# A change to a kernel

A Trainium2 kernel in raw Bass. Each change is traced through the code before it is run; then its result is given, and at the end why.

## The inputs

From the reference program:

~~~python
D_MODEL = 1024
BATCH = 1
SEQ = 512
DEPTH = 2
DEC_BATCH = 1
DEC_SEQ = 64
PAST_LEN = 256
CHUNK = 64
Q_BLOCK = 128
N_HEADS = 8
Q_LORA = 256
KV_LORA = 128
NOPE_DIM = 64
ROPE_DIM = 32
V_DIM = 64
QK_DIM = NOPE_DIM + ROPE_DIM
ATTN_W = N_HEADS * V_DIM
POOL_W = D_MODEL - ATTN_W
POOL_WINDOWS = (2, 4, 8, 16)
POOL_GROUPS = len(POOL_WINDOWS)
POOL_GC = POOL_W // POOL_GROUPS
POOL_HIST = max(POOL_WINDOWS) - 1
IN_W = Q_LORA + KV_LORA + ROPE_DIM + POOL_W
MIX_W = ATTN_W + POOL_W
D_FF = 128 * ((8 * D_MODEL // 3 + 127) // 128)
N_EXPERTS = 8
TOP_K = 2
D_EXPERT = D_FF // 2
N_DENSE = (DEPTH + 1) // 2
N_MOE = DEPTH // 2
ROPE_THETA = 10000.0
EPS = 1e-6
ATTN_SCALE = QK_DIM ** -0.5
NEG_INF = -1e30
kernel_name = 'hymba_mla_pool_stream_step'
~~~

The reference program's inputs, by name, type and shape:

~~~text
x_prompt: float32 [1, 512, 1024]
x_sample: float32 [1, 64, 1024]
c_prompt: float32 [1, 1024]
c_sample: float32 [1, 1024]
cache_ckv: float32 [2, 1, 256, 128]
cache_krope: float32 [2, 1, 256, 32]
state_pool: float32 [2, 1, 15, 512]
g_mix: float32 [2, 1024]
g_ffn: float32 [2, 1024]
w_ada: float32 [2, 1024, 6144]
b_ada: float32 [2, 6144]
w_in: float32 [2, 1024, 928]
g_q_lat: float32 [2, 256]
g_kv_lat: float32 [2, 128]
w_uq: float32 [2, 256, 768]
w_ukv: float32 [2, 128, 1024]
g_qn_nope: float32 [2, 64]
g_qn_rope: float32 [2, 32]
g_kn_nope: float32 [2, 64]
g_kn_rope: float32 [2, 32]
w_pool: float32 [2, 4, 128, 128]
pool_scale: float32 [2, 512]
w_out: float32 [2, 1024, 1024]
w_ffn_gate: float32 [1, 1024, 2816]
w_ffn_up: float32 [1, 1024, 2816]
w_ffn_down: float32 [1, 2816, 1024]
w_router: float32 [1, 1024, 8]
b_router: float32 [1, 8]
w_exp_gate: float32 [1, 8, 1024, 1408]
w_exp_up: float32 [1, 8, 1024, 1408]
w_exp_down: float32 [1, 8, 1408, 1024]
~~~

## The kernel

This version passes the check below. Parts that the changes do not touch are left out, as marked.

~~~python
from contextlib import ExitStack
import concourse.bass as bass
from concourse import mybir
ALU = mybir.AluOpType
ACT = mybir.ActivationFunctionType
F32 = mybir.dt.float32
U32 = mybir.dt.uint32
F32R = mybir.dt.float32r
AX = mybir.AxisListType
P = 128
D = 1024
KD = D // P
T_P, T_S = 512, 64
T = T_P + T_S
HALF = T // 2
DEPTH = 2
PAST = 256
CHUNK = 64
NH = 8
Q_LORA, KV_LORA = 256, 128
NOPE, ROPE, VD = 64, 32, 64
QK = NOPE + ROPE
LAT = Q_LORA + KV_LORA + ROPE
POOL_G = 4
HIST = 15
N_EXP = 8
F_EXP = 1408
KF = F_EXP // P
W_GU = F_EXP // 4
W_DN = D // 4
GRP_T = 3
# ... lines 32 to 41 left out
N_DENSE_PARTS = 2
EPS = 1e-6
SCALE = QK ** -0.5
NEG = -1e30
TILES = [(t * P, min(P, T - t * P)) for t in range((T + P - 1) // P)]
KEYS = T_P + PAST + T_S
KTILES = [(t * P, min(P, KEYS - t * P)) for t in range((KEYS + P - 1) // P)]
NT, NKT = len(TILES), len(KTILES)
EXT = HIST + T_P + HIST + T_S
S_AT = HIST + T_P
SLOTS = 5
SLOT = 2 * KF * P
ADA_W = 256
ADA_PARTS = KD // 2
ADA_JOBS = 6 * DEPTH
EXP_N = KF + KD // 2
UNITS = [(i, h) for i in range(NT) for h in range(NH)]
# ... lines 59 to 77 stand in the diff
        def sb(name, shape, dt=F32):
            return ctx.enter_context(nc.sbuf_tensor(name, shape, dt))
        def sem(name):
            return ctx.enter_context(nc.semaphore(name))
        PS = ctx.enter_context(nc.psum_tensor("PS", [P, 8, 512], F32))
        big = sb("big", [P, SLOTS * SLOT + KD * T])
        ring = big[:, 0:SLOTS * SLOT].rearrange("p (s n) -> p s n", s=SLOTS)
        x = sb("x", [P, KD, T])
        hT = big[:, SLOTS * SLOT:].rearrange("p (k t) -> p k t", k=KD)
        dT = hT[:, 4:8, :]
# ... lines 88 to 93 left out
        ident = sb("ident", [P, P])
        ones = sb("ones", [P, P])
        eps = sb("eps", [P, 1])
        cs = sb("cs", [P, 2, NT, ROPE])
        ptab = sb("ptab", [P, POOL_G, 16])
        gmix = sb("gmix", [P, DEPTH, 2, KD])
        glat = sb("glat", [P, DEPTH, 3])
        g96 = sb("g96", [QK, DEPTH, 2])
        grow = sb("grow", [P, DEPTH, 2, ROPE])
        pscale = sb("pscale", [P, DEPTH, POOL_G])
        wr = sb("wr", [P, KD, N_EXP])
# ... lines 105 to 109 left out
        iota8 = sb("iota8", [P, N_EXP])
# ... lines 111 to 123 left out
        before = sb("before", [P, P])
# ... lines 125 to 128 left out
        zeros = sb("zeros", [P, D // 8])
        mixer_only = ctx.enter_context(ExitStack())
        def msb(name, shape, dt=F32):
            return mixer_only.enter_context(nc.sbuf_tensor(name, shape, dt))
        work = msb("work", [P, NH * (T + KEYS) + NKT * 512])
# ... lines 134 to 139 stand in the diff
        win = msb("win", [P, 2, EXT])
        rstd = msb("rstd", [P, T])
        tok = msb("tok", [P, 2, NH * QK])
        sq = msb("sq", [P, 2, NH * QK])
        ropeA = msb("ropeA", [P, NH, ROPE])
        ropeB = msb("ropeB", [P, NH, ROPE])
        ropeX = msb("ropeX", [P, NH, ROPE])
        kr = msb("kr", [P, NKT, ROPE])
# ... lines 148 to 156 left out
        bada = msb("bada", [P, DEPTH, 48])
        wpool = msb("wpool", [P, POOL_G * P])
# ... lines 159 to 178 left out
        rows4 = rest[:, 0:4 * D].rearrange("p (t n) -> p t n", t=4)
        hg = rest[:, GRP_T * F_EXP:GRP_T * (F_EXP + D)].rearrange("p (t n) -> p t n", t=GRP_T)
        const_in, x_in = sem("const_in"), sem("x_in")
        past_in = sem("past_in")
        out_sem = sem("stored")
        slot_full = [sem(f"slot_full{i}") for i in range(SLOTS)]
        setup = sem("setup")
# ... lines 186 to 191 stand in the diff
        rinv_done, rb_done = sem("rinv_done"), sem("rb_done")
        h_prompt, h_sample = sem("h_prompt"), sem("h_sample")
        z_done, z_stat, zn_done, lat_T, lat_done = sem("z_done"), sem("z_stat"), sem("zn_done"), sem("lat_T"), sem("lat_done")
        kr_done = sem("kr_done")
        u_done, u_copied, win_done, d_done, pool_done, pool_copied = (
            sem("u_done"), sem("u_copied"), sem("win_done"), sem("d_done"), sem("pool_done"), sem("pool_copied"))
        qk_done, qk_sq, qk_sum, qk_rms, qk_norm, krc_done, qk_T, qk_copied = (
            sem("qk_done"), sem("qk_sq"), sem("qk_sum"), sem("qk_rms"), sem("qk_norm"), sem("krc_done"), sem("qk_T"), sem("qk_copied"))
        v_copied = sem("v_copied")
        s_done, max_done, exp_done, pT_done, pT_copied, pv_done, o_scaled, o_T, o_copied = (
            sem("s_done"), sem("max_done"), sem("exp_done"), sem("pT_done"), sem("pT_copied"), sem("pv_done"), sem("o_scaled"),
            sem("o_T"), sem("o_copied"))
        mask_in = sem("mask_in")
        y_done, x_done = sem("y_done"), sem("x_done")
        silu_done, mid_done, acc_done = (
            sem("silu_done"), sem("mid_done"), sem("acc_done"))
        h_split_hi, h_split_lo, dw_split_hi, dw_split_lo, mid_split_hi, mid_split_lo, dense_unit = (
            sem("h_split_hi"), sem("h_split_lo"), sem("dw_split_hi"), sem("dw_split_lo"), sem("mid_split_hi"), sem("mid_split_lo"),
            sem("dense_unit"))
# ... lines 211 to 225 left out
        y_dst = nc.dram_tensor("y_slots", ((N_LIST - 1) * GRP, D), F32, kind="Internal").ap()
# ... lines 227 to 235 left out
        def dense_half(u):
            if u < 2 * KF:
                return u // 2, u % 2 * D, D
            m, j = (u - 2 * KF) // 2, u % 2
            return KF + m // 2, (m % 2) * KF * P + j * 6 * P, (KF - 6 if j else 6) * P
        def half(m, j):
            if m < 8:
# ... lines 243 to 251 stand in the diff
                self.eng, self.s, self.n = eng, s, 0
            def step(self, ins):
                ins.then_inc(self.s, 1)
# ... lines 255 to 258 left out
        def _(sp):
            def ffn_release(e, c):
                return dw_split_lo, e * DENSE_UNITS + (2 * c + 2 if c < KF else 2 * KF + 4 * (c - KF) + 4)
            def released(kind, n):
                if kind == "ada":
                    return ada_done, n + 1
# ... lines 265 to 271 stand in the diff
                    return ffn_release(n // EXP_N, n % EXP_N)
                return y_done, KD * n + 2 * int(kind[1]) + 2
            def fill(kind, n, src, width):
                if PREVIOUS[kind, n] is not None:
                    sp.wait_ge(*released(*PREVIOUS[kind, n]))
                s_ = SLOT_OF[kind, n]
                sp.dma_start(ring[:, s_, 0:width], src).then_inc(slot_full[s_], 16)
# ... lines 279 to 286 stand in the diff
            def store_caches(l):
                sp.wait_ge(lat_done, NT * (l + 1))
                sp.dma_start(o["ckv"][l, :, 0:T_P], ckvT[:, 0:T_P]).then_inc(out_sem, 16)
                sp.dma_start(o["ckv"][l, :, T_P:T], ckvT[:, T_P + PAST:KEYS]).then_inc(out_sem, 16)
                sp.wait_ge(kr_done, NT * (l + 1))
                sp.dma_start(o["krope"][l, :, 0:4, :], kr[:, 0:4, :]).then_inc(out_sem, 16)
                sp.dma_start(o["krope"][l, 0:T_S, 4, :], kr[0:T_S, NKT - 1, :]).then_inc(out_sem, 16)
                sp.wait_ge(u_copied, POOL_G * 3 * (l + 1))
                sp.dma_start(o["pool"][l, :, :, 0, :], uE[:, :, S_AT - HIST:S_AT]).then_inc(out_sem, 16)
                sp.dma_start(o["pool"][l, :, :, 1, :], uE[:, :, EXT - HIST:EXT]).then_inc(out_sem, 16)
            sp.dma_start(cT[:], d["c"]).then_inc(c_in, 16)
# ... lines 298 to 306 stand in the diff
                sp.dma_start(g96[0:NOPE, l, :], d["g_nope"][l]).then_inc(const_in, 16)
                for j in range(2):
                    sp.dma_start(grow[:, l, j, :], d["g_rope"][l, j].partition_broadcast(P)).then_inc(const_in, 16)
            sp.dma_start(br[:], d["b_router"].partition_broadcast(P)).then_inc(const_in, 16)
            sp.dma_start(wpool[:], d["w_pool"][0]).then_inc(const_in, 16)
            for j in range(2):
                sp.dma_start(kr[:, 4 + j, :], d["krope"][0, j]).then_inc(past_in, 16)
# ... lines 314 to 327 stand in the diff
            for e in range(N_DENSE_PARTS):
                for c in range(EXP_N):
                    fill("dense", e * EXP_N + c, d["w_gu"][e, c] if c < KF else d["w_dn"][e, c - KF], 2 * D if c < KF else SLOT)
            fill_projections(1)
            sp.wait_ge(acc_done, KD * N_DENSE_PARTS + 1)
            sp.wait_ge(qk_copied, 2 * QKT)
            sp.wait_ge(out_sem, 16 * 6)
            for b in range(2):
                sp.dma_start(kr[:, 4 + b, :], d["krope"][1, b]).then_inc(past_in, 16)
            sp.dma_start(ckvT[:, T_P:T_P + PAST], d["ckv"][1]).then_inc(past_in, 16)
            sp.dma_start(work[QK:QKM, 0:NH * (T + KEYS)], d["chunk_mask"]).then_inc(mask_in, 16)
            sp.dma_start(wpool[:], d["w_pool"][1]).then_inc(wpool_in, 16)
            sp.wait_ge(d_done, 4)
            sp.dma_start(uE[:, :, S_AT:S_AT + HIST], d["hist"][1]).then_inc(past_in, 16)
# ... lines 342 to 379 left out
        def _(pe):
            def have(kind, n):
                pe.wait_ge(slot_full[SLOT_OF[kind, n]], 16 * FILL_OF[kind, n])
                return SLOT_OF[kind, n]
# ... lines 384 to 414 left out
            def ada_here(l, stage, i):
                if l == 0:
                    for kind, n in ADA_AT.get((stage, i), ()):
                        if kind == "chunk":
                            ada_chunk(n)
                        else:
                            ada_turn(n)
            def mixer(l):
                def latents(t):
                    at, n = TILES[t]
                    if at + n > T_P:
                        pe.wait_ge(h_sample, KD * (2 * l + 1))
                    if t >= 2:
# ... lines 428 to 436 stand in the diff
                    mm.then_inc(z_done, 1)
                def latents_turn(t):
# ... lines 439 to 442 left out
                    for b in range(3):
                        mm = pe.transpose(PS[:, 2 + t % 2, b * P:b * P + n], tok[0:n, t % 2, b * P:(b + 1) * P], ident[0:n, 0:n])
                    mm.then_inc(lat_T, 1)
                for t in range(NT):
# ... lines 447 to 466 stand in the diff
                pe.wait_ge(lat_done, NT * (l + 1))
                pe.wait_ge(kr_done, NT * (l + 1))
# ... lines 469 to 476 stand in the diff
                            pe.wait_ge(v_copied, NKT * l + j - NT - 1)
                    if j < NT:
                        at, n = TILES[j]
                        for h in range(2):
                            for k in range(2):
                                mm = pe.matmul(PS[0:n, b0 + h, 0:384], qlT[:, k, at:at + n], wq[:, k, h * 384:(h + 1) * 384],
                                               start=(k == 0), stop=(k == 1))
                    else:
                        at, n = KTILES[j - NT]
                        for h in range(2):
                            mm = pe.matmul(PS[0:n, b0 + h, :], ckvT[:, at:at + n], wk[:, h * 512:(h + 1) * 512], start=True, stop=True)
                    mm.then_inc(qk_done, 1)
                def heads_turn(j):
                    at, n = TILES[j] if j < NT else KTILES[j - NT]
                    pe.wait_ge(qk_norm, QKT * l + j + 1)
                    if j >= NT:
# ... lines 493 to 527 stand in the diff
                def scores(u):
                    i, h = UNITS[u]
                    at, n = TILES[i]
                    k0, nk = (0, at + P) if i < 4 else (T_P, PAST + T_S)
                    if u >= S_BUF:
                        pe.wait_ge(exp_done, U * l + u - S_BUF + 1)
# ... lines 534 to 536 left out
                def probs_turn(u):
                    i, h = UNITS[u]
                    n = TILES[i][1]
                    pe.wait_ge(exp_done, U * l + u + 1)
                    if u >= P_BUF:
                        pe.wait_ge(pT_copied, U * l + u - P_BUF + 1)
# ... lines 543 to 545 left out
                def values(u):
# ... lines 547 to 549 left out
                    if h == 0 and i >= 2:
                        pe.wait_ge(o_copied, NT * l + i - 1)
# ... lines 552 to 562 left out
                for u in range(U + 3):
                    if u < U:
                        scores(u)
                    if 2 <= u < U + 2:
                        probs_turn(u - 2)
                    if u >= 3:
                        values(u - 3)
# ... lines 570 to 585 stand in the diff
                    for u in range(DENSE_UNITS):
                        pe.wait_ge(dw_split_lo, e * DENSE_UNITS + u + 1)
# ... lines 588 to 731 left out
        def _(act):
# ... lines 733 to 750 left out
            def norm(n):
                l, which = n // 2, n % 2
                if which == 1:
                    squares(n)
                act.wait_ge(ms_done, n + 1)
                act.activation(rms[:, 0, :], PS[0:NORM_T, 6, 0:NORM_N], ACT.Sqrt, bias=eps[0:NORM_T, :], scale=1.0 / D).then_inc(rms_done, 1)
                act.wait_ge(mod_done, 6 * l + 3 * which + 2)
                act.wait_ge(amod_done, n + 1)
                for k in range(KD):
                    act.wait_ge(hn_done, KD * n + k + 1)
                    act.activation(hT[:, k, 0:T_P], hT[:, k, 0:T_P], ACT.Identity, bias=mod[:, l, 24 * which + k, 0:1],
                                   scale=amod[:, l, which, k, 0:1]).then_inc(h_prompt, 1)
            def ada_rows(job):
                act.wait_ge(ada_done, ADA_PARTS * (job + 1))
                if job:
                    act.wait_ge(modT_done, job)
                act.copy(modrow[:], PS[:, 7, 0:ADA_W]).then_inc(row_done, 1)
            def ada_here(l, stage, i):
                if l == 0:
                    for kind, n in ADA_AT.get((stage, i), ()):
                        if kind == "chunk" and n % ADA_PARTS == ADA_PARTS - 1:
                            ada_rows(n // ADA_PARTS)
            def mixer(l):
                for t, (at, n) in enumerate(TILES):
                    act.wait_ge(z_done, NT * l + t + 1)
                    if t >= 2 or l > 0:
                        act.wait_ge(kr_done, NT * l + t - 1)
                    b = t % 2
                    for j, (c0, w) in enumerate(((0, Q_LORA), (Q_LORA, KV_LORA), (Q_LORA + KV_LORA, ROPE))):
                        chain.step(act.activation(sq[0:n, b, c0:c0 + w], PS[0:n, b, c0:c0 + w], ACT.Square,
                                                  scale=float(w) ** -0.5, accum_out=stat[0:n, b, j:j + 1]))
                    chain.sync()
# ... lines 783 to 800 stand in the diff
                    act.wait_ge(qk_done, QKT * l + j + 1)
                    if j >= 2:
                        act.wait_ge(qk_sum, QKT * l + j - 1)
                    if j < NT:
                        act.activation(sq[0:n, j % 2, :].rearrange("p (h n) -> p h n", h=2), PS[0:n, b0:b0 + 2, 0:384],
                                       ACT.Square).then_inc(qk_sq, 1)
                    else:
                        act.activation(sq[0:n, j % 2, 0:512], PS[0:n, b0, :], ACT.Square).then_inc(qk_sq, 1)
                        act.copy(V[0:n, j - NT, :], PS[0:n, b0 + 1, :]).then_inc(v_copied, 1)
                    act.wait_ge(qk_sum, QKT * l + j + 1)
                    chain.step(act.activation(rst[0:n, j % 2, 0:8], stat[0:n, j % 2, 0:8], ACT.Sqrt, bias=eps[0:n, :], scale=1.0 / NOPE))
                    act.activation(rst[0:n, j % 2, 8:16], stat[0:n, j % 2, 8:16], ACT.Sqrt, bias=eps[0:n, :],
# ... lines 813 to 824 stand in the diff
                    at, n = TILES[i]
                    act.wait_ge(o_T, NT * l + i + 1)
                    act.copy(hT[:, 0:4, at:at + n], PS[:, O_BANK[i % 2], :].rearrange("p (b t) -> p b t", b=4)[:, :, 0:n]).then_inc(o_copied, 1)
                for u in range(U):
                    i, h = UNITS[u]
                    at, n = TILES[i]
                    nk = at + P if i < 4 else PAST + T_S
                    act.wait_ge(max_done, U * l + u + 1)
                    if u >= S_BUF:
                        act.wait_ge(pT_done, U * l + u - S_BUF + 1)
                    if h == 0 and i >= 2:
                        act.wait_ge(o_scaled, NT * l + i - 1)
                    act.activation(prob[0:n, u % S_BUF, 0:nk], PS[0:n, u % S_BUF, 0:nk], ACT.Exp, bias=nmax[0:n, u % S_BUF:u % S_BUF + 1],
                                   accum_out=psumr[0:n, i % 2, h:h + 1]).then_inc(exp_done, 1)
# ... lines 839 to 844 stand in the diff
                kat = at if t < 4 else T_P + PAST
                act.wait_ge(lat_T, NT * l + t + 1)
                for b in range(2):
                    chain.step(act.activation(qlT[:, b, at:at + n], PS[:, 2 + t % 2, b * P:b * P + n], ACT.Copy, scale=glat[:, l, b:b + 1]))
                if l == 1 and t == 0:
                    act.wait_ge(out_sem, 16 * 6)
                act.activation(ckvT[:, kat:kat + n], PS[:, 2 + t % 2, 2 * P:2 * P + n], ACT.Copy, scale=glat[:, l, 2:3]).then_inc(lat_done, 1)
            def heads_out(l, j):
                at, n = TILES[j] if j < NT else KTILES[j - NT]
# ... lines 854 to 860 stand in the diff
                act.wait_ge(h_prompt, KD * (2 * l + 2))
                for k in range(KD):
                    act.wait_ge(h_sample, KD * (2 * l + 1) + k + 1)
                    act.copy(h_hi[:, k, :], hT[:, k, :]).then_inc(h_split_hi, 1)
                act.wait_ge(out_sem, 16 * 6)
                with act.Fori(0, N_DENSE_PARTS) as e:
                    def split(u):
                        c, a, w = dense_half(u)
                        s_ = SLOT_OF["dense", c]
                        act.wait_ge(slot_full[s_], (e * (EXP_N // SLOTS) + FILL_OF["dense", c]) * 16)
                        act.wait_ge(dense_unit, e * DENSE_UNITS + u + 1)
                        act.copy(dw_hi[:, u % 2, 0:w], ring[:, s_, a:a + w]).then_inc(dw_split_hi, 1)
                    split(0)
                    for u in range(DENSE_UNITS):
                        if u + 1 < DENSE_UNITS:
                            split(u + 1)
                        if u < 2 * KF and u % 2 == 1:
                            c, b0 = u // 2, 4 * (u // 2 % 2)
# ... lines 879 to 937 left out
            def experts():
                for u in range(3):
                    split_unit(0, u)
                for t, (at, n) in enumerate(TILES):
# ... lines 942 to 944 left out
                    b0 = 2 + 2 * (t % 2)
                    act.copy(rows4[0:n, t % 2, :].rearrange("p (b n) -> p b n", b=2), PS[0:n, b0:b0 + 2, :]).then_inc(rows_copied, 1)
# ... lines 947 to 956 left out
            act.activation(scT[:, :, 0:2], cT[:], ACT.Silu).then_inc(silu_c, 1)
            act.wait_ge(setup, 1)
# ... lines 959 to 968 stand in the diff
        @block.vector
        def _(dve):
# ... lines 971 to 983 left out
            def norm(n):
                dve.wait_ge(rms_done, n + 1)
                dve.reciprocal(rms[:, 1, :], rms[:, 0, :]).then_inc(rinv_done, 1)
                dve.wait_ge(rb_done, n + 1)
                for k in range(KD):
                    dve.tensor_tensor(hT[:, k, :].rearrange("p (h t) -> p h t", h=2), x[:, k, :].rearrange("p (h t) -> p h t", h=2),
                                      PS[:, 6:8, 0:HALF], ALU.mult).then_inc(hn_done, 1)
# ... lines 991 to 1002 left out
            def ada_here(l, stage, i):
                if l == 0:
                    for kind, n in ADA_AT.get((stage, i), ()):
                        if kind == "turn":
                            modulation(n)
# ... lines 1008 to 1013 left out
            def rotate(dst, src, tab, t, n, heads):
# ... lines 1015 to 1018 left out
                chain.step(dve.tensor_tensor(A, src, cos, ALU.mult))
                chain.step(dve.tensor_tensor(B[:, :, 0:hr], src[:, :, hr:ROPE], sin[:, :, 0:hr], ALU.mult))
                chain.step(dve.tensor_tensor(B[:, :, hr:ROPE], src[:, :, 0:hr], sin[:, :, hr:ROPE], ALU.mult))
# ... lines 1022 to 1028 stand in the diff
                    chain.step(dve.reciprocal(rst[0:n, b, 0:3], rst[0:n, b, 0:3]))
                    chain.sync()
                    if t >= 2:
                        dve.wait_ge(lat_T, NT * l + t - 1)
                    chain.step(dve.tensor_scalar(tok[0:n, b, 0:Q_LORA], PS[0:n, b, 0:Q_LORA], rst[0:n, b, 0:1], None, ALU.mult))
                    dve.tensor_scalar(tok[0:n, b, Q_LORA:Q_LORA + KV_LORA], PS[0:n, b, Q_LORA:Q_LORA + KV_LORA], rst[0:n, b, 1:2],
                                      None, ALU.mult).then_inc(zn_done, 1)
# ... lines 1036 to 1048 stand in the diff
                    dve.wait_ge(win_done, POOL_G * l + b + 1)
                    s = win[:, b % 2, :]
                    chain.step(dve.scalar_tensor_tensor(out=dT[:, b, 0:T_P], in0=s[:, HIST:S_AT], scalar=1.0 / w, in1=uE[:, b, HIST:S_AT],
                                                        op0=ALU.mult, op1=ALU.subtract))
                    dve.scalar_tensor_tensor(out=dT[:, b, T_P:T], in0=s[:, S_AT + HIST:EXT], scalar=1.0 / w, in1=uE[:, b, S_AT + HIST:EXT],
                                             op0=ALU.mult, op1=ALU.subtract).then_inc(d_done, 1)
                for j in range(QKT):
                    n = TILES[j][1] if j < NT else KTILES[j - NT][1]
                    b, b0 = j % 2, Q_BANK[j % 2]
                    dve.wait_ge(qk_sq, QKT * l + j + 1)
                    if j >= 2:
                        dve.wait_ge(qk_T, 2 * (QKT * l + j - 1))
                    if j < NT:
                        heads = sq[0:n, b, :].rearrange("p (h c) -> p h c", h=NH)
                        chain.step(dve.tensor_reduce(stat[0:n, b, 0:8], heads[:, :, 0:NOPE], AX.X, ALU.add))
                        dve.tensor_reduce(stat[0:n, b, 8:16], heads[:, :, NOPE:QK], AX.X, ALU.add).then_inc(qk_sum, 1)
# ... lines 1065 to 1072 left out
                    if j < NT:
                        for g in range(2):
                            src = PS[0:n, b0 + g, 0:384].rearrange("p (h c) -> p h c", h=4)
# ... lines 1076 to 1086 left out
                U = len(UNITS)
# ... lines 1088 to 1094 left out
                def copy_probs(u):
# ... lines 1096 to 1100 left out
                    src, dst = PS[:, S_BUF + u % P_BUF, :], probT[:, u % P_BUF, :]
                    if i < 4:
                        w = (i + 1) * P
                        dve.tensor_copy(dst[:, 0:w], src[:, 0:w]).then_inc(pT_copied, 1)
                    else:
                        v = lambda b, n_, lo, hi: b[0:n_, lo * P:hi * P].rearrange("p (b t) -> p b t", t=P)[:, :, 0:n]
                        chain.step(dve.tensor_copy(v(dst, P, 0, 2), v(src, P, 0, 2)))
                        dve.tensor_copy(v(dst, T_S, 2, 3), v(src, T_S, 2, 3)).then_inc(pT_copied, 1)
                def outputs_scale(i):
                    n = TILES[i][1]
                    dve.wait_ge(exp_done, U * l + NH * (i + 1))
                    chain.step(dve.reciprocal(rinv[0:n, :], psumr[0:n, i % 2, :]))
                    chain.sync()
                    dve.wait_ge(pv_done, U * l + NH * (i + 1))
                    if i >= 1:
                        dve.wait_ge(o_T, NT * l + i)
                    dve.tensor_tensor(otok[0:n, :].rearrange("p (h v) -> p h v", h=NH), PS[0:n, O_BANK[i % 2], :].rearrange("p (h v) -> p h v", h=NH),
                                      rinv[0:n, :].unsqueeze(2).to_broadcast([n, NH, VD]), ALU.mult).then_inc(o_scaled, 1)
                for u in range(U + 3):
                    if u < U:
                        largest(u)
                    if 2 <= u < U + 2:
# ... lines 1123 to 1128 stand in the diff
                    dve.wait_ge(y_done, KD * l + m + 1)
                    add_gated(2 * (m % 3), l, m, 16, x_done)
                    if m:
# ... lines 1132 to 1276 left out
            def ffn(l):
# ... lines 1278 to 1280 left out
                with dve.Fori(0, N_DENSE_PARTS) as e:
# ... lines 1282 to 1284 left out
                        dve.tensor_tensor(dw_lo[:, u % 2, 0:w], ring[:, SLOT_OF["dense", c], a:a + w], dw_hi[:, u % 2, 0:w].bitcast(F32),
                                          ALU.subtract).then_inc(dw_split_lo, 1)
                    split(0)
                    for u in range(DENSE_UNITS + 1):
                        turned = 2 <= u <= 2 * KF and u % 2 == 0
                        if turned:
                            c, b0 = u // 2 - 1, 4 * ((u // 2 - 1) % 2)
                            dve.wait_ge(silu_done, e * KF + c + 1)
                            dve.wait_ge(dense_unit, e * DENSE_UNITS + 2 * c + 4)
                            dve.tensor_tensor(mid[:, c % 2, :].rearrange("p (h t) -> p h t", h=2), sg[:, c % 2, :].rearrange("p (h t) -> p h t", h=2),
                                              PS[:, b0 + 2:b0 + 4, 0:HALF], ALU.mult).then_inc(mid_done, 1)
# ... lines 1296 to 1307 left out
                dve.memset(uE[:, :, 0:HIST], 0.0).then_inc(setup, 1)
            dve.memset(scT[:], 0.0).then_inc(c_cleared, 1)
            dve.memset(ones[:], 1.0).then_inc(acc_done, 1)
# ... lines 1311 to 1326 stand in the diff
        @block.gpsimd
        def _(pool):
            chain = Chain(pool, pool_chain)
            def tables(l):
                if l:
                    pool.wait_ge(qk_norm, QKT)
                hr = ROPE // 2
                for j, tab in enumerate((qtab, ktab)):
                    for half, lo, hi in ((0, 0, ROPE), (1, 0, hr), (1, hr, ROPE)):
                        ga, gb = (lo, hi) if half == 0 else (hr - lo, hr - lo + hr)
                        pool.tensor_tensor(tab[:, half, :, lo:hi], cs[:, half, :, lo:hi],
                                           grow[:, l, j, ga:gb].unsqueeze(1).to_broadcast([P, NT, hi - lo]), ALU.mult).then_inc(tab_done, 1)
            def norm(n):
                l, which = n // 2, n % 2
                pool.wait_ge(mod_done, 6 * l + 3 * which + 2)
                pool.wait_ge(amod_done, n + 1)
                for k in range(KD):
                    pool.wait_ge(hn_done, KD * n + k + 1)
                    pool.tensor_scalar(hT[:, k, T_P:T], hT[:, k, T_P:T], amod[:, l, which, k, 1:2], mod[:, l, 24 * which + k, 1:2],
                                       ALU.mult, ALU.add).then_inc(h_sample, 1)
            def windows(l):
                pool.wait_ge(setup, l + 1)
                pool.wait_ge(past_in, 64 * (l + 1))
                for b in range(POOL_G):
                    pool.wait_ge(u_copied, 3 * (POOL_G * l + b + 1))
                    if b >= 1 or l:
                        pool.wait_ge(d_done, POOL_G * l + b)
                    src = uE[:, b, :]
                    for i in range(b + 1):
                        dst = win[:, (b + b - i) % 2, :]
# ... lines 1357 to 1360 left out
                        src = dst
                    pool.tensor_tensor(src[:, HIST:HIST + 16], src[:, HIST:HIST + 16], ptab[:, b, :], ALU.mult).then_inc(win_done, 1)
            def rope_keys(l):
                for j in range(NKT):
                    n = KTILES[j][1]
                    jj = j + NT
                    pool.wait_ge(qk_T, 2 * (QKT * l + jj - 1))
                    rows = tok[0:n, jj % 2, :].rearrange("p (h c) -> p h c", h=NH)
                    pool.tensor_copy(rows[:, :, NOPE:QK], kr[0:n, j:j + 1, :].to_broadcast([n, NH, ROPE])).then_inc(krc_done, 1)
            pool.memset(zeros[:], 0.0).then_inc(zero_set, 1)
# ... lines 1371 to 1382 stand in the diff
            pool.wait_ge(pos_done, 1)
            for k in range(2):
                for t, (at, n) in enumerate(TILES):
# ... lines 1386 to 1400 left out
            with pool.Fori(0, pool.value_load(tab[0:1, 13:14], min_val=N_EXP, max_val=N_EXP + MAX_OVER)) as i:
                pool.wait_ge(g_T, (i + 1) * GRP_T)
                n = gather(i + 1)
                dst = y_dst.rearrange("(g t p) n -> g p t n", t=GRP_T, p=P)[bass.ds(i, 1)].rearrange("a p t n -> (a p) t n")
# ... lines 1405 to 1419 left out
def constants():
# ... lines 1421 to 1425 left out
    cs = np.stack([np.concatenate([c, c], 1), np.concatenate([-s, s], 1)]).astype(np.float32)
    cs = cs.reshape(2, NT, P, ROPE).transpose(2, 0, 1, 3)
    ptab = np.ones((P, POOL_G, 16), np.float32)
# ... lines 1429 to 1431 left out
    iota8 = np.tile(np.arange(N_EXP, dtype=np.float32), (P, 1))
    p = np.arange(P)
    before = (p[:, None] < p[None, :]).astype(np.float32)
# ... lines 1435 to 1444 left out
def kernel(**inp):
# ... lines 1446 to 1453 left out
    w_lat = w_in[..., :LAT].transpose(0, 2, 1, 3)
# ... lines 1455 to 1511 left out
~~~

## The check

Each version is built for the chip and then run in the instruction-level simulator with its race detector on. The run must end, and the outputs must be finite and agree with the reference within bounds. A version can fail by a data race, a semaphore race, a deadlock, NaN or inf, wrong values, a read of memory that it has not written, or a refusal by the build. The simulator fills memory that was never written with NaN and refuses most reads of bytes that still belong to an earlier tile.

## Change 1, to the kernel above

~~~diff
--- before.py
+++ after.py
@@ -59,19 +59,24 @@
 MASKS = T_P // P
 QKM = QK + MASKS
 S_BUF, P_BUF = 3, 2
-CHUNKS = [("ada", n, n % SLOTS) for n in range(2 * ADA_PARTS)]
-CHUNKS += [("t0", 0, 3), ("t1", 0, 4), ("u0", 0, 0), ("u1", 0, 1), ("q", 0, 2)]
-CHUNKS += [("ada", n, (3, 4, 0, 1)[n % 4]) for n in range(2 * ADA_PARTS, ADA_JOBS * ADA_PARTS)]
-CHUNKS += [("o0", 0, 2), ("o1", 0, 3), ("o2", 0, 4), ("o3", 0, 0)]
-CHUNKS += [("dense", e * EXP_N + c, (c + 1) % SLOTS) for e in range(N_DENSE_PARTS) for c in range(EXP_N)]
-CHUNKS += [("t0", 1, 1), ("t1", 1, 2), ("u0", 1, 3), ("u1", 1, 4), ("q", 1, 0), ("o0", 1, 1), ("o1", 1, 2), ("o2", 1, 3), ("o3", 1, 4)]
+def ada_slot(n):
+    return n % SLOTS if n < 2 * ADA_PARTS else 1 + n % (2 if n < 20 else 3 if n < 30 else 4)
+CHUNKS = [("ada", n, ada_slot(n)) for n in range(2 * ADA_PARTS)]
+CHUNKS += [("u0", 0, 3), ("u1", 0, 4), ("q", 0, 0)]
+CHUNKS += [("ada", n, ada_slot(n)) for n in range(2 * ADA_PARTS, ADA_JOBS * ADA_PARTS)]
+CHUNKS += [("o0", 0, 0), ("o1", 0, 1), ("o2", 0, 2), ("o3", 0, 3)]
+CHUNKS += [("dense", e * EXP_N + c, (c + 4) % SLOTS) for e in range(N_DENSE_PARTS) for c in range(EXP_N)]
+CHUNKS += [("t0", 1, 4), ("t1", 1, 0), ("u0", 1, 1), ("u1", 1, 2), ("q", 1, 3), ("o0", 1, 4), ("o1", 1, 0), ("o2", 1, 1), ("o3", 1, 2)]
 SLOT_OF = {(kind, n): s for kind, n, s in CHUNKS}
 FILL_OF = {(kind, n): [x[2] for x in CHUNKS[:i + 1]].count(s) for i, (kind, n, s) in enumerate(CHUNKS)}
 PREVIOUS = {(kind, n): next(((k, m) for k, m, r in reversed(CHUNKS[:i]) if r == s), None) for i, (kind, n, s) in enumerate(CHUNKS)}
 EVENTS = [e for n in range(2 * ADA_PARTS, ADA_JOBS * ADA_PARTS)
           for e in ([("chunk", n), ("turn", n // ADA_PARTS)] if n % ADA_PARTS == ADA_PARTS - 1 else [("chunk", n)])]
-STEPS = [("u", 2), ("u", 2), ("u", 3)] + [("q", j) for j in range(NT + NKT)]
-STEPS += [("a", u) for u in range(len(UNITS)) if u % 8 < 7]
+STEPS = [("t", t) for t in range(1, NT)] + [("q", j // 2) for j in range(2 * (NT + NKT))]
+STEPS += [("a", u) for u in range(len(UNITS)) if u % 8 < 5]
+U_AT = {j: i for i, j in enumerate((0, 1, 3, 4, 6, 7, 9, 10))}
+U_COPIES = (1, 2, 1, 2, 1, 2, 1, 2)
+DIFF_AT = {u: b for b, u in enumerate((8, 14, 20, 26))}
 ADA_AT = {step: [e for e, at in zip(EVENTS, STEPS) if at == step] for step in STEPS}
 def build(nc, d, o):
     with ExitStack() as ctx:
@@ -134,6 +139,7 @@
         qT = work[0:QKM, 0:NH * T].rearrange("p (h t) -> p h t", h=NH)
         kT = work[0:QKM, NH * T:NH * (T + KEYS)].rearrange("p (h t) -> p h t", h=NH)
         V = work[:, NH * (T + KEYS):].rearrange("p (t n) -> p t n", t=NKT)
+        w_lat = work[:, NH * (T + KEYS):NH * (T + KEYS) + KD * LAT]
         qlT = msb("qlT", [P, 2, T])
         ckvT = msb("ckvT", [P, KEYS])
         uE = msb("uE", [P, POOL_G, EXT])
@@ -186,6 +192,7 @@
         gains_set = sem("gains_set")
         silu_c = sem("silu_c")
         ada_done, row_done, modT_done, mod_done, amod_done = sem("ada_done"), sem("row_done"), sem("modT_done"), sem("mod_done"), sem("amod_done")
+        lat_in, mod_in = sem("lat_in"), sem("mod_in")
         c_in, c_cleared, wpool_in = sem("c_in"), sem("c_cleared"), sem("wpool_in")
         tab_done = sem("tab_done")
         squared, ssum_done, ms_done, rms_done, hn_done = sem("squared"), sem("ssum_done"), sem("ms_done"), sem("rms_done"), sem("hn_done")
@@ -243,9 +250,9 @@
                 return j * 4 * W_GU, 4 * W_GU
             return j * 6 * W_DN, (6 - j) * W_DN
         ROUNDS = [0, 1, 2, 2 + N_DENSE_PARTS, 3 + N_DENSE_PARTS]
-        U_BANK, Q_BANK, O_BANK = (4, 0, 4, 0), (2, 0), (5, 6)
+        U_BANK, Q_BANK, O_BANK, POOL_BANK = 6, (2, 0), (5, 6), (1, 2, 0, 7)
         QKT = NT + NKT
-        CONSTS = 19
+        CONSTS = 17
         block = ctx.enter_context(nc.Block())
         class Chain:
             def __init__(self, eng, s):
@@ -265,7 +272,7 @@
                 if kind in ("t0", "t1"):
                     return z_done, NT * (n + 1)
                 if kind in ("u0", "u1"):
-                    return u_done, POOL_G * n + 2 * int(kind[1]) + 2
+                    return u_done, 2 * POOL_G * n + 4 * int(kind[1]) + 4
                 if kind == "q":
                     return qk_done, QKT * (n + 1)
                 if kind == "dense":
@@ -279,8 +286,9 @@
             def fill_ada(n):
                 fill("ada", n, d["ada"][n // ADA_PARTS, n % ADA_PARTS], 2 * D)
             def fill_projections(l):
-                fill("t0", l, d["w_t0"][l], 4 * LAT)
-                fill("t1", l, d["w_t1"][l], 4 * LAT)
+                if l:
+                    fill("t0", l, d["w_t0"][l], 4 * LAT)
+                    fill("t1", l, d["w_t1"][l], 4 * LAT)
                 fill("u0", l, d["w_u"][l, 0], 2 * D)
                 fill("u1", l, d["w_u"][l, 1], 2 * D)
                 fill("q", l, d["w_q"][l], 2 * NH * QK + 2 * 512)
@@ -298,9 +306,14 @@
             sp.dma_start(ident[:], d["ident"]).then_inc(c_in, 16)
             for n in range(SLOTS):
                 fill_ada(n)
+            for dst, src in ((bada, "b_ada"), (gmix, "g_norm")):
+                sp.dma_start(dst[:], d[src]).then_inc(mod_in, 16)
             sp.dma_start(x[:], d["x"]).then_inc(x_in, 16)
-            for dst, src in ((cs, "cs"), (ptab, "ptab"), (bada, "b_ada"), (gmix, "g_norm"),
-                             (glat, "g_lat"), (pscale, "pool_scale"), (wr, "w_router"), (iota8, "iota8"),
+            for n in range(SLOTS, 2 * ADA_PARTS):
+                fill_ada(n)
+            for q in range(2):
+                sp.dma_start(w_lat[:, 4 * LAT * q:4 * LAT * (q + 1)], d[f"w_t{q}"][0]).then_inc(lat_in, 16)
+            for dst, src in ((cs, "cs"), (ptab, "ptab"), (glat, "g_lat"), (pscale, "pool_scale"), (wr, "w_router"), (iota8, "iota8"),
                              (before, "before"), (econst, "econst"), (tok_id, "tok_id")):
                 sp.dma_start(dst[:], d[src]).then_inc(const_in, 16)
             for l in range(DEPTH):
@@ -314,14 +327,11 @@
             sp.dma_start(ckvT[:, T_P:T_P + PAST], d["ckv"][0]).then_inc(past_in, 16)
             sp.dma_start(uE[:, :, S_AT:S_AT + HIST], d["hist"][0]).then_inc(past_in, 16)
             sp.dma_start(work[QK:QKM, 0:NH * (T + KEYS)], d["chunk_mask"]).then_inc(mask_in, 16)
-            for n in range(SLOTS, 2 * ADA_PARTS):
-                fill_ada(n)
             fill_projections(0)
             for n in range(2 * ADA_PARTS, ADA_JOBS * ADA_PARTS):
                 fill_ada(n)
-                if n == 2 * ADA_PARTS + 3:
+                if n == ADA_AT["a", 2][0][1] + 3:
                     store_caches(0)
-                if n == ADA_AT["a", 0][0][1] + 3:
                     fill("o0", 0, d["w_o"][0, 0], 2 * D)
             for j in range(1, 4):
                 fill(f"o{j}", 0, d["w_o"][0, j], 2 * D)
@@ -428,9 +438,12 @@
                         pe.wait_ge(kr_done, NT * l + t - 1)
                     for k in range(KD):
                         kind = f"t{k // 4}"
-                        w = ring[:, SLOT_OF[kind, l], (k % 4) * LAT:(k % 4 + 1) * LAT]
+                        w = ring[:, SLOT_OF[kind, l], (k % 4) * LAT:(k % 4 + 1) * LAT] if l else w_lat[:, k * LAT:(k + 1) * LAT]
                         if t == 0 and k % 4 == 0:
-                            have(kind, l)
+                            if l:
+                                have(kind, l)
+                            else:
+                                pe.wait_ge(lat_in, 16 * (k // 4 + 1))
                         if t == 0:
                             pe.wait_ge(h_prompt, KD * 2 * l + k + 1)
                         mm = pe.matmul(PS[0:n, t % 2, 0:LAT], hT[:, k, at:at + n], w, start=(k == 0), stop=(k == KD - 1))
@@ -447,20 +460,19 @@
                     latents(t)
                     if t >= 1:
                         latents_turn(t - 1)
+                    ada_here(l, "t", t)
                 latents_turn(NT - 1)
                 pe.wait_ge(hn_done, KD * (2 * l + 1))
-                for b in range(POOL_G):
+                def pool_rows(i):
+                    b, h = i // 2, i % 2
                     s = have(f"u{b // 2}", l)
-                    if b == 1:
-                        pe.wait_ge(kr_done, NT * (l + 1))
-                    if b >= 2:
-                        pe.wait_ge(u_copied, 3 * (POOL_G * l + b - 1))
-                    for h in range(2):
-                        for k in range(KD):
-                            mm = pe.matmul(PS[:, U_BANK[b] + h, 0:HALF], ring[:, s, (b % 2) * D + k * P:(b % 2) * D + (k + 1) * P],
-                                           hT[:, k, h * HALF:(h + 1) * HALF], start=(k == 0), stop=(k == KD - 1))
+                    if i:
+                        pe.wait_ge(u_copied, 3 * POOL_G * l + sum(U_COPIES[:i]))
+                    for k in range(KD):
+                        mm = pe.matmul(PS[:, U_BANK, 0:HALF], ring[:, s, (b % 2) * D + k * P:(b % 2) * D + (k + 1) * P],
+                                       hT[:, k, h * HALF:(h + 1) * HALF], start=(k == 0), stop=(k == KD - 1))
                     mm.then_inc(u_done, 1)
-                    ada_here(l, "u", b)
+                pool_rows(0)
                 s = have("q", l)
                 wq = ring[:, s, 0:2 * NH * QK].rearrange("p (k n) -> p k n", k=2)
                 wk = ring[:, s, 2 * NH * QK:2 * NH * QK + 1024]
@@ -469,8 +481,6 @@
                 pe.wait_ge(past_in, 64 * (l + 1))
                 def project(j):
                     b0 = Q_BANK[j % 2]
-                    if j == 1:
-                        pe.wait_ge(u_copied, 3 * POOL_G * (l + 1))
                     if j >= 2:
                         pe.wait_ge(qk_norm, QKT * l + j - 1)
                         if j >= NT + 2:
@@ -493,35 +503,33 @@
                         pe.wait_ge(krc_done, NKT * l + j - NT + 1)
                     for h in range(2):
                         half_ = 2 * j + h
-                        if half_ >= 3:
-                            pe.wait_ge(qk_copied, 2 * QKT * l + half_ - 2)
-                        else:
-                            pe.wait_ge(u_copied, 3 * POOL_G * (l + 1))
+                        if half_ >= 2:
+                            pe.wait_ge(qk_copied, 2 * QKT * l + half_ - 1)
                         for q in range(4):
                             c = 4 * h + q
-                            mm = pe.transpose(PS[0:QK, 4 + half_ % 3, q * P:q * P + n], tok[0:n, j % 2, c * QK:(c + 1) * QK], ident[0:n, 0:n])
+                            mm = pe.transpose(PS[0:QK, 4 + half_ % 2, q * P:q * P + n], tok[0:n, j % 2, c * QK:(c + 1) * QK], ident[0:n, 0:n])
                         mm.then_inc(qk_T, 1)
                 for j in range(QKT):
                     project(j)
                     if j >= 1:
                         heads_turn(j - 1)
+                    if j and j in U_AT:
+                        pool_rows(U_AT[j])
                     ada_here(l, "q", j)
                 heads_turn(QKT - 1)
                 pe.wait_ge(qk_copied, 2 * QKT * (l + 1))
                 pe.wait_ge(v_copied, NKT * (l + 1))
-                if l == 1:
-                    pe.wait_ge(wpool_in, 16)
-                else:
-                    pe.wait_ge(const_in, 16 * CONSTS)
-                for b in range(POOL_G):
+                def pool_groups(i):
+                    b, h = i // 2, i % 2
                     pe.wait_ge(d_done, POOL_G * l + b + 1)
-                    if b >= 2:
-                        pe.wait_ge(pool_copied, POOL_G * l + b - 1)
-                    for h in range(2):
-                        mm = pe.matmul(PS[:, U_BANK[b] + h, 0:HALF], wpool[:, b * P:(b + 1) * P],
-                                       dT[:, b, h * HALF:(h + 1) * HALF], start=True, stop=True)
-                    mm.then_inc(pool_done, 1)
-                pe.wait_ge(pool_copied, POOL_G * (l + 1))
+                    if i == 0:
+                        pe.wait_ge(exp_done, U * (l + 1))
+                        pe.wait_ge(*((wpool_in, 16) if l else (const_in, 16 * CONSTS)))
+                        pe.wait_ge(mod_done, ADA_JOBS)
+                    if i >= len(POOL_BANK):
+                        pe.wait_ge(pool_copied, 2 * POOL_G * l + i - len(POOL_BANK) + 1)
+                    pe.matmul(PS[:, POOL_BANK[i % 4], 0:HALF], wpool[:, b * P:(b + 1) * P], dT[:, b, h * HALF:(h + 1) * HALF],
+                              start=True, stop=True).then_inc(pool_done, 1)
                 U = len(UNITS)
                 pe.wait_ge(mask_in, 16 * (l + 1))
                 pe.wait_ge(v_copied, NKT * (l + 1))
@@ -570,16 +578,22 @@
                     if u >= NH + 4 and (u - 4) % NH == 0:
                         outputs_turn((u - 4) // NH - 1)
                     ada_here(l, "a", u)
+                    if u >= U:
+                        for i in range(4 * (u - U), min(4 * (u - U) + 4, 2 * POOL_G)):
+                            pool_groups(i)
                 outputs_turn(NT - 1)
-                pe.wait_ge(o_copied, NT * (l + 1))
+                pe.wait_ge(pool_copied, 2 * POOL_G * (l + 1))
                 for m in range(KD):
                     s = have(f"o{m // 2}", l)
                     if m >= 3:
                         pe.wait_ge(x_done, KD * l + m - 2)
                     for h in range(2):
-                        for k in range(KD):
+                        for q in range(KD):
+                            k = (q + 4) % KD
+                            if m == 0 and h == 0 and q == 4:
+                                pe.wait_ge(o_copied, NT * (l + 1))
                             mm = pe.matmul(PS[:, 2 * (m % 3) + h, 0:HALF], ring[:, s, (m % 2) * D + k * P:(m % 2) * D + (k + 1) * P],
-                                           hT[:, k, h * HALF:(h + 1) * HALF], start=(k == 0), stop=(k == KD - 1))
+                                           hT[:, k, h * HALF:(h + 1) * HALF], start=(q == 0), stop=(q == KD - 1))
                     mm.then_inc(y_done, 1)
             def ffn(l):
                 with pe.Fori(0, N_DENSE_PARTS) as e:
@@ -783,18 +797,21 @@
                     act.activation(rst[0:n, b, 0:3], stat[0:n, b, 0:3], ACT.Sqrt, bias=eps[0:n, :]).then_inc(z_stat, 1)
                     if t >= 1:
                         latents_out(l, t - 1)
+                    ada_here(l, "t", t)
                 latents_out(l, NT - 1)
-                for b in range(POOL_G):
-                    act.wait_ge(u_done, POOL_G * l + b + 1)
-                    if b == 0:
-                        act.wait_ge(win_done, POOL_G * l) if l else None
-                        act.wait_ge(d_done, POOL_G * l) if l else None
-                        act.wait_ge(out_sem, 16 * 6 * l) if l else None
-                    b0 = U_BANK[b]
-                    act.copy(uE[:, b, HIST:HIST + HALF], PS[:, b0, 0:HALF]).then_inc(u_copied, 1)
-                    act.copy(uE[:, b, HIST + HALF:HIST + T_P], PS[:, b0 + 1, 0:T_P - HALF]).then_inc(u_copied, 1)
-                    act.copy(uE[:, b, S_AT + HIST:EXT], PS[:, b0 + 1, T_P - HALF:HALF]).then_inc(u_copied, 1)
-                    ada_here(l, "u", b)
+                def pool_rows(i):
+                    b, h = i // 2, i % 2
+                    act.wait_ge(u_done, 2 * POOL_G * l + i + 1)
+                    if l and i == 0:
+                        act.wait_ge(win_done, POOL_G * l)
+                        act.wait_ge(d_done, POOL_G * l)
+                        act.wait_ge(out_sem, 16 * 6 * l)
+                    if h == 0:
+                        act.copy(uE[:, b, HIST:HIST + HALF], PS[:, U_BANK, 0:HALF]).then_inc(u_copied, 1)
+                    else:
+                        act.copy(uE[:, b, HIST + HALF:HIST + T_P], PS[:, U_BANK, 0:T_P - HALF]).then_inc(u_copied, 1)
+                        act.copy(uE[:, b, S_AT + HIST:EXT], PS[:, U_BANK, T_P - HALF:HALF]).then_inc(u_copied, 1)
+                pool_rows(0)
                 for j in range(QKT):
                     n = TILES[j][1] if j < NT else KTILES[j - NT][1]
                     b0 = Q_BANK[j % 2]
@@ -813,12 +830,14 @@
                                    scale=1.0 / ROPE).then_inc(qk_rms, 1)
                     if j >= 1:
                         heads_out(l, j - 1)
+                    if j and j in U_AT:
+                        pool_rows(U_AT[j])
                     ada_here(l, "q", j)
                 heads_out(l, QKT - 1)
-                for b in range(POOL_G):
-                    act.wait_ge(pool_done, POOL_G * l + b + 1)
-                    b0 = U_BANK[b]
-                    act.activation(hT[:, 4 + b, :].rearrange("p (h t) -> p h t", h=2), PS[:, b0:b0 + 2, 0:HALF], ACT.Copy,
+                def pool_groups(i):
+                    b, h = i // 2, i % 2
+                    act.wait_ge(pool_done, 2 * POOL_G * l + i + 1)
+                    act.activation(hT[:, 4 + b, h * HALF:(h + 1) * HALF], PS[:, POOL_BANK[i % 4], 0:HALF], ACT.Copy,
                                    scale=pscale[:, l, b:b + 1]).then_inc(pool_copied, 1)
                 U = len(UNITS)
                 def outputs(i):
@@ -839,6 +858,8 @@
                     if u >= NH + 5 and (u - 5) % NH == 0:
                         outputs((u - 5) // NH - 1)
                     ada_here(l, "a", u)
+                for i in range(2 * POOL_G):
+                    pool_groups(i)
                 outputs(NT - 1)
             def latents_out(l, t):
                 at, n = TILES[t]
@@ -854,7 +875,7 @@
                 dst = (qT if j < NT else kT)[0:QK, :, at:at + n]
                 for h in range(2):
                     act.wait_ge(qk_T, 2 * (QKT * l + j) + h + 1)
-                    src = PS[0:QK, 4 + (2 * j + h) % 3, :].rearrange("p (b t) -> p b t", b=4)[:, :, 0:n]
+                    src = PS[0:QK, 4 + (2 * j + h) % 2, :].rearrange("p (b t) -> p b t", b=4)[:, :, 0:n]
                     act.activation(dst[:, 4 * h:4 * h + 4, :], src, ACT.Copy,
                                    scale=g96[:, l, (0 if j < NT else 1):(1 if j < NT else 2)]).then_inc(qk_copied, 1)
             def ffn(l):
@@ -959,10 +980,11 @@
             ada_rows(0)
             squares(0)
             ada_rows(1)
-            act.wait_ge(const_in, 16 * CONSTS)
-            act.wait_ge(gains_set, 2)
             for l in range(DEPTH):
                 norm(2 * l)
+                if l == 0:
+                    act.wait_ge(const_in, 16 * CONSTS)
+                    act.wait_ge(gains_set, 2)
                 mixer(l)
                 norm(2 * l + 1)
                 ffn(l) if l == 0 else experts()
@@ -1022,7 +1044,6 @@
                 chain.sync()
                 return dve.tensor_tensor(dst, A, B, ALU.add)
             def mixer(l):
-                dve.wait_ge(tab_done, 6 * (l + 1))
                 for t, (at, n) in enumerate(TILES):
                     b = t % 2
                     dve.wait_ge(z_stat, NT * l + t + 1)
@@ -1036,13 +1057,14 @@
                     chain.step(dve.tensor_scalar(ropeX[0:n, 0, :], PS[0:n, b, Q_LORA + KV_LORA:LAT], rst[0:n, b, 2:3], None, ALU.mult))
                     chain.sync()
                     kt = t if t < 4 else NKT - 1
+                    if t == 0:
+                        dve.wait_ge(tab_done, 6 * (l + 1))
                     if l == 1 and t == 0:
                         dve.wait_ge(out_sem, 16 * 6)
                         dve.wait_ge(krc_done, NKT)
                     rotate(kr[0:n, kt:kt + 1, :], ropeX[0:n, 0:1, :], ktab, t, n, 1).then_inc(kr_done, 1)
-                for b in range(POOL_G):
-                    ada_here(l, "u", b)
-                for b in range(POOL_G):
+                    ada_here(l, "t", t)
+                def pool_diff(b):
                     if b == 0:
                         dve.wait_ge(u_copied, 3 * POOL_G * (l + 1))
                     w = 2 << b
@@ -1123,6 +1145,8 @@
                         copy_probs(u - 2)
                     if u >= NH + 3 and (u - 3) % NH == 0:
                         outputs_scale((u - 3) // NH - 1)
+                    if u in DIFF_AT:
+                        pool_diff(DIFF_AT[u])
                     ada_here(l, "a", u)
                 outputs_scale(NT - 1)
                 for m in range(KD):
@@ -1311,16 +1335,18 @@
             dve.memset(logit[:], 0.0).then_inc(dense_unit, 2)
             dve.memset(uE[:, :, 0:HIST], 0.0)
             dve.memset(eps[:], EPS).then_inc(setup, 1)
-            dve.wait_ge(const_in, 16 * CONSTS)
-            dve.memset(g96[NOPE:QK, :, :], 1.0).then_inc(gains_set, 1)
-            dve.wait_ge(gains_set, 1)
-            dve.tensor_scalar(g96[:, :, 0], g96[:, :, 0], SCALE, None, ALU.mult).then_inc(gains_set, 1)
+            dve.wait_ge(mod_in, 32)
             modulation(0)
             for m in range(KD):
                 sum_squares(0, m)
             modulation(1)
             for l in range(DEPTH):
                 norm(2 * l)
+                if l == 0:
+                    dve.wait_ge(const_in, 16 * CONSTS)
+                    dve.memset(g96[NOPE:QK, :, :], 1.0).then_inc(gains_set, 1)
+                    dve.wait_ge(gains_set, 1)
+                    dve.tensor_scalar(g96[:, :, 0], g96[:, :, 0], SCALE, None, ALU.mult).then_inc(gains_set, 1)
                 mixer(l)
                 norm(2 * l + 1)
                 ffn(l) if l == 0 else experts()
@@ -1371,12 +1397,13 @@
             pool.memset(lists[:], 0.0).then_inc(zero_set, 1)
             pool.wait_ge(zero_set, 2)
             pool.dma_start(list_dst.rearrange("(g p) o -> g (p o)", p=P), lists[:]).then_inc(y_stored, 16)
-            pool.wait_ge(const_in, 16 * CONSTS)
             for l in range(DEPTH):
+                norm(2 * l)
+                if l == 0:
+                    pool.wait_ge(const_in, 16 * CONSTS)
                 tables(l)
-                norm(2 * l)
+                rope_keys(l)
                 windows(l)
-                rope_keys(l)
                 norm(2 * l + 1)
             pool.wait_ge(y_cleared, 16)
             pool.wait_ge(y_stored, 16)
~~~

### Trace

Step 1. The hunks in order.
- Tables: `ada_slot`, a new `CHUNKS` without t0/t1 of layer 0, shifted slots, `STEPS` with a "t" stage, `U_AT`, `U_COPIES`, `DIFF_AT`.
- `w_lat` aliases V in `work`; semaphores `lat_in` and `mod_in` are new.
- `U_BANK` 6, `POOL_BANK` (1,2,0,7), `CONSTS` 17; u releases counted per half.
- SP: bada and gmix move to `mod_in`, w_lat goes by two DMAs on `lat_in`, store and o0 fill move.
- PE: latents read `w_lat`, `pool_rows` runs inside the q loop, transposes use banks 4 and 5, `pool_groups` runs after attention, y is summed from k=4.
- ACT and DVE: matching moves; the `const_in` waits come after `norm(0)`.
- Pool: norm, tables, `rope_keys`, then windows.

Step 2. Slots. `ADA_PARTS` is 4, with 48 chunks. Chunks 0..7 take slots 0,1,2,3,4,0,1,2; u0, u1 and q take 3, 4, 0. Chunks 8..19 alternate between 1 and 2. Chunk 20 takes slot 1+2=3 after u0, so its fill waits `u_done` 4. Chunk 31 takes slot 4 after u1, so it waits `u_done` 8. Does PE need either chunk too early? There are 50 events and 4+24+25=53 steps. Events 0..3 are chunks 8..11 at t1..t4; q0 holds turn 2 and chunk 12; q5 holds turn 4 and chunk 20; q11 holds 29 and 30; a0 holds 31; a2 holds 32. `pool_rows(3)` is at j=4 and `pool_rows(7)` at j=10, so both releases precede the uses. `ADA_AT["a", 2][0][1] + 3` is 35. The store then waits `u_copied` 12 and o0 waits `qk_done` 12, both met before attention. No cycle here.

Step 3. Dense slots are (c+4)%5 and `EXP_N` is 15, so both passes agree with `SLOT_OF`. Layer 1 takes 4,0,1,2,3,4,0,1,2 after dense c=10..14 in slots 4,0,1,2,3. The expert fills after that are in left-out lines.

Step 4. `CONSTS`: 9 table loads, 6 for the layers, br and wpool make 17. `mod_in` has two DMAs and DVE waits 32, the full total. bada and gmix are therefore ready. ACT and DVE wait `const_in` before their mixers; Pool waits it before tables, and PE before wpool.

Step 5. `w_lat` extent: V has 7*512=3584 columns and `KD * LAT` is 8*416=3328, so it fits. The mask DMA stops at column NH*(T+KEYS), below it. V is first written after `qk_done` of j=5, which follows every layer-0 latent matmul on PE, and matmuls complete in order. The aliasing is closed.

Step 6. Who orders the landing of `w_lat`? SP issues, with no wait between:
`for q in range(2): sp.dma_start(w_lat[...], d[f"w_t{q}"][0]).then_inc(lat_in, 16)`.
PE waits `pe.wait_ge(lat_in, 16 * (k // 4 + 1))`: 16 at k=0, 32 at k=4. Can 16 be reached without the first DMA complete? Each DMA adds 16 as up to sixteen engine completions. The Trainium skill's page "DMA: Bandwidth & Descriptors" states that engines finish independently, completion is not FIFO per issuing engine, and two in-flight DMAs sharing a semaphore let an intermediate multiple of 16 be met by a mixture. So 16 may consist of, for example, 10 increments from q=0 and 6 from q=1. The k=0 matmul would then read columns still being written. Nothing in SP's stream or in another PE wait covers this: `have("t0", 0)` formerly used a slot's own semaphore, and the layer-0 branch replaces it. `h_prompt` follows x and the modulation, not these loads. The 32 at k=4 is sound; the 16 at k=0 is not. Elsewhere in the printed text, `past_in` 64, `const_in` 16*CONSTS and `out_sem` 96 wait for complete batches.

Step 7. PSUM bank 6 in the q loop. Transposes now use 4 + half%2 and wait `qk_copied` half-1, which means half-2 has been copied. `pool_rows(i)` waits the prefix of (1,2,1,2,...): i=1 waits 1, i=2 waits 3, i=7 waits 10, matching one ACT copy for h=0 and two for h=1. The norm's reads of banks 6 and 7 end at `hn_done`, which PE awaits. Attention reuses bank 6 after `qk_copied` 24, and ACT issues that after `pool_rows(7)` in its FIFO.

Step 8. Banks 0 and 1 lose the `u_copied` wait in `project(1)`. Their latent readers are covered by the retained `pe.wait_ge(kr_done, NT * (l + 1))`, and banks 2 and 3 by `lat_done`. Ada chunks at t1 write bank 7 after t0 waited all eight `h_prompt`, so DVE's norm reads are finished.

Step 9. Pool order: `rope_keys` reads kr[4] and kr[5] before its own `past_in` wait. Its first wait is `qk_T` 2*(12l+4), 8 or 32, and PE raises those counts only after its own `past_in` 64*(l+1) and `kr_done`. This is ordered transitively. Windows then need `u_copied`, and `pool_diff` at u=8,14,20,26 feeds `d_done` back, so there is no cycle.

Step 10. `pool_groups`: four at u=40, four at u=41. Group 0 waits `exp_done` 40 and `mod_done` 12. The last turn is event 49, step a33, so the wait can be met. `exp_done` 40 needs `pT_done` 37, given at u=38. Group 4 waits `pool_copied` 1; ACT reaches its groups before `outputs(4)`. Each ACT write lands in the half of hT[4+b] whose matmul has completed.

Step 11. y sums: `pool_copied` 8(l+1) covers k=4..7 and `o_copied` is awaited at q=4 before k=0..3. Bank 5, m=2's second half, comes after that wait. Closed.

Step 12. The remaining changes show ordered accesses. The one open place is the first latent matmul's wait for 16 on a semaphore that two unordered DMAs raise. It is met in the first mixer, before any other doubtful point, as a wait that different increments can satisfy; the overlapping read of `w_lat` is its consequence. A detector that treats same-queue DMA completions as ordered would let the version through, and the left-out expert fills remain unchecked. The forecast is a semaphore race on `lat_in`.

Verdict before the run: it fails with a semaphore race (chance of passing: 36 in 100).

### Result

The version failed with a semaphore race.

~~~text
SemaphoreRace: PE (I-725) waits for semaphore $117 lat_in >= 16, which can be met by SP (I-68) (incremented it to 16) and also by SP (I-69) (incremented it to 32): on hardware the wait may pass after either.
~~~

## Trying a fix

Step 6 of the trace found this fault. PE I-725 is the k = 0 wait for `lat_in` at 16; SP I-68 and I-69 are the two `w_lat` loads on semaphore $117. Waiting for the full batch of 32 ties the read to both landings.

~~~diff
--- before.py
+++ after.py
@@ -444,5 +444,5 @@
                                 have(kind, l)
                             else:
-                                pe.wait_ge(lat_in, 16 * (k // 4 + 1))
+                                pe.wait_ge(lat_in, 32)
                         if t == 0:
                             pe.wait_ge(h_prompt, KD * 2 * l + k + 1)
~~~

Only two DMAs raise `lat_in`, so 32 needs every increment of both and no later one exists. The wait at k = 4 becomes a harmless repeat. Neither load waits for PE's latents, so no cycle appears. The other printed batch waits, `mod_in`, `past_in`, `const_in` and `out_sem`, hold. The remaining risk is a later fault that this one hid, chiefly the shifted slots against the expert fills in left-out lines. Chance of passing: 77 in 100.

The patched version passed the check.

The run confirms that no wait on `lat_in` below the full 32 was needed for the program to end correctly; the patched version was not run on a chip. It removes the ambiguity and orders more than needed: the matmul at k = 0 now also waits for the second half of `w_lat`, giving up the overlap of that load with k = 0 to 3. The second half's wait was already sound.

## Why change 1 failed

The case turns on a wait below the full total of two DMAs in flight on one semaphore: such a wait does not say which of them has landed. The Trainium skill's page "DMA: Bandwidth & Descriptors" gives this for hardware, where completion is not FIFO per issuing engine. A chip could be harmed by the unpatched version (not run). Before the change, `slot_full` of slots 3 and 4 gave each load its own semaphore.

The trace in hindsight. Step 6 decided the case. Recounted and correct are the 17 constants, the 3328 columns of `w_lat` within 3584, and chunks 20 and 31 reusing slots 3 and 4. The patched version leaves the moved work of steps 7 to 11 unchanged, so the check accepts the bank 6 schedule, the Pool order, `pool_groups` and the reordered sums together; it shows nothing about a chip. Step 3 left the expert fills open because their lines are left out, and the patched version passes with them unchanged. Step 12's remark that a detector assuming queue order would let the version through is settled: this checker does not assume it.

To carry over. Where several DMAs in flight together raise one semaphore, check every wait for less than their full total: such a wait does not say which DMA has landed. It is sound only when the increments that it does not count are ordered after the wait or after the increments that it counts.
